# A change to a kernel

A Trainium2 kernel in raw Bass for eight cores. Each change is traced through the code before it is run; then its result is given, and at the end why.

## The inputs

From the reference program:

~~~python
D_MODEL = 1024
BATCH = 4
SEQ = 8192
DEPTH = 1
N_MEM = 256
HEAD_DIM = 64
N_ATTN_HEADS = 8
N_MEM_HEADS = 4
POOL_WINDOWS = (2, 4, 8, 16)
N_POOL_GROUPS = 4
POOL_GROUP_DIM = 64
D_ATTN = N_ATTN_HEADS * HEAD_DIM
D_POOL = N_POOL_GROUPS * POOL_GROUP_DIM
D_XMEM = N_MEM_HEADS * HEAD_DIM
D_MIX = D_ATTN + D_POOL + D_XMEM
D_IN = 3 * D_ATTN + D_POOL + D_XMEM
DILATED = ((128, 1), (512, 4), (2048, 16))
BLK = 128
D_FF = 4 * D_MODEL
EPS = 1e-6
kernel_name = 'hymba_dilated_pool_memory_layer'
def setup_inputs(seed: int = 0) -> dict:
    key = jax.random.key(seed)
    ks = jax.random.split(key, 13)
    def nrm(k, shape, fan_in):
        return jax.random.normal(k, shape, jnp.float32) * (fan_in ** -0.5)
    def gain(k, shape):
        return 1.0 + 0.1 * jax.random.normal(k, shape, jnp.float32)
    return {
        'x': jax.random.normal(ks[0], (BATCH, SEQ, D_MODEL), jnp.float32),
        'mem': jax.random.normal(ks[1], (BATCH, N_MEM, D_MODEL), jnp.float32),
        'g_mix': gain(ks[2], (DEPTH, D_MODEL)),
        'w_in': nrm(ks[3], (DEPTH, D_MODEL, D_IN), D_MODEL),
        'g_mem': gain(ks[4], (DEPTH, D_MODEL)),
        'w_mem_kv': nrm(ks[5], (DEPTH, D_MODEL, 2 * D_XMEM), D_MODEL),
        'w_pool': nrm(ks[6], (DEPTH, N_POOL_GROUPS, POOL_GROUP_DIM, POOL_GROUP_DIM), POOL_GROUP_DIM),
        'pool_scale': gain(ks[7], (DEPTH, D_POOL)),
        'w_out': nrm(ks[8], (DEPTH, D_MIX, D_MODEL), D_MIX),
        'g_ffn': gain(ks[9], (DEPTH, D_MODEL)),
        'w_ff1': nrm(ks[10], (DEPTH, D_MODEL, D_FF), D_MODEL),
        'w_ff2': nrm(ks[11], (DEPTH, D_FF, D_MODEL), D_FF),
        'g_final': gain(ks[12], (D_MODEL,)),
    }
~~~

## The kernel

This version passes the check below. Parts that the changes do not touch are left out, as marked.

~~~python
import numpy as np
from contextlib import ExitStack
import concourse.bass as bass
import concourse.mybir as mybir
from concourse.bass_utils import run_bass_kernel_spmd
F32 = mybir.dt.float32
BF16 = mybir.dt.bfloat16
AF = mybir.ActivationFunctionType
ALU = mybir.AluOpType
D = 1024
SEQ = 8192
NB = 4
TOK = 512
NHALO = 4
# ... lines 15 to 18 left out
P_V, P_K, P_Q, P_UM = 0, 1, 2, 3
# ... lines 20 to 23 left out
NPIECES = 23
G_MIX, G_FFN, G_FIN, G_MEM = 0, 1, 2, 3
# ... lines 26 to 31 left out
class DmaSem:
    __slots__ = ("sem", "val")
    def __init__(self, sem):
        self.sem = sem
        self.val = 0
class Tracker:
    def __init__(self, nc, es):
# ... lines 39 to 41 left out
        self.sem = {k: es.enter_context(nc.semaphore("sem_" + k)) for k in self.eng}
        self.cnt = {k: 0 for k in self.eng}
# ... lines 44 to 46 left out
    def wait(self, e, tok):
        if tok is None:
            return
        sem, val, prod = tok
        if prod == "pe" and e == "pe":
            return
        key = (e, id(sem))
        if self.waited.get(key, 0) >= val:
            return
        self.waited[key] = val
        self.eng[e].wait_ge(sem, val)
# ... lines 58 to 65 left out
    def _post(self, tok, reads, writes):
        for b in reads:
            b.r = [t for t in b.r if t[0] is not tok[0]] + [tok]
        for b in writes:
            b.w = tok
            b.r = []
    def op(self, e, fn, reads=(), writes=(), mark=True):
        self._pre(e, reads, writes)
        ins = fn()
        self.ninst[e] += 1
        if mark:
            self.cnt[e] += 1
            ins.then_inc(self.sem[e], 1)
            tok = (self.sem[e], self.cnt[e], e)
        else:
            tok = (self.sem[e], self.cnt[e] + 1, e)
        self._post(tok, reads, writes)
        return tok
    def dma(self, e, dsem, out, in_, reads=(), writes=(), **kw):
        self._pre(e, reads, writes)
        ins = self.eng[e].dma_start(out=out, in_=in_, **kw)
        self.ninst[e] += 1
        dsem.val += 16
        ins.then_inc(dsem.sem, 16)
        tok = (dsem.sem, dsem.val, "dma")
        self._post(tok, reads, writes)
        return tok
def build_nc(n_own=NOWN, races=False):
    nc = bass.Bass("TRN2", target_bir_lowering=False, **(dict(detect_race_conditions=True) if races else {}))
    NT = NHALO + n_own
    def din(name, shape, dtype=F32):
        return nc.dram_tensor(name, shape, dtype, kind="ExternalInput").ap()
# ... lines 98 to 108 left out
    sc = nc.dram_tensor("wscratch", [NPIECES, 128, 4096], BF16).ap()
    vs = nc.dram_tensor("vscratch", [2, TOK, 768], BF16).ap()
    with ExitStack() as es:
        T = Tracker(nc, es)
        def sb(name, shape, dtype):
            return es.enter_context(nc.sbuf_tensor(name, shape, dtype))
        def psum(name, shape, dtype):
            return es.enter_context(nc.psum_tensor(name, shape, dtype))
        def dsem(name):
            return DmaSem(es.enter_context(nc.semaphore(name)))
# ... lines 119 to 122 left out
        ring_sem = [dsem(f"ringsem{i}") for i in range(NRING)]
        cast_sem = [dsem(f"castsem{i}") for i in range(NRING)]
        wb_sem = [dsem(f"wbsem{i}") for i in range(NRING)]
        KT = sb("KT", [128, 4, KSLOTS * TOK], BF16)
        b_KT = bufs("KT", KSLOTS)
        Vd1 = sb("Vd1", [128, 5, 4 * 192], BF16)
        b_Vd1 = bufs("Vd1_", 5)
# ... lines 130 to 146 left out
        X = [sb(f"X{i}", [128, 8, TOK], F32) for i in range(2)]
        b_X = [bufs(f"X{i}_", 8) for i in range(2)]
        x_sem = {q: [[dsem(f"xsem_{q}{i}_{h}") for h in range(2)] for i in range(3)] for q in ("sp", "pool")}
        out_sem = [[dsem(f"osem{i}_{h}") for h in range(2)] for i in range(2)]
# ... lines 151 to 155 left out
        b_aT = bufs("aT", 16)
        X.append(aT[:].rearrange("p a t -> p (a t)").bitcast(F32).rearrange("p (k t) -> p k t", k=8))
        b_X.append(bufs("X2_", 8))
# ... lines 159 to 164 left out
        val = sb("val", [128, TOK], F32)
        b_den, b_val = bufs("den", 2), bufs("val", 2)
# ... lines 167 to 170 left out
        ACC = [(acc[i], [b_acc[i]]) for i in range(2)]
# ... lines 172 to 179 left out
        gc = sb("gc", [128, 4, 8], F32)
        csm_t = sb("csm_t", [128, 8], F32)
        cpc_t = sb("cpc_t", [128, 2, 16], F32)
        b_g = Buf("g")
        ones = sb("ones", [128, 128], F32)
        ones_b = sb("ones_b", [128, 128], BF16)
        b_ones = Buf("ones")
        mm = [psum(f"mm{i}", [128, 512], F32) for i in range(2)]
        b_mm = bufs("mm", 2)
        scb = [psum(f"sc{i}", [128, 2, 512], F32) for i in range(2)]
        b_sc = bufs("sc", 2)
        ob = [psum(f"ob{i}", [128, 512], F32) for i in range(2)]
        b_ob = bufs("ob", 2)
        b_half = bufs("schalf", 4)
        SC_EARLY = [(scb[i // 2][:, i % 2, :], b_half[i]) for i in range(4)]
        def join_halves():
            for i in range(2):
                for b_ in b_half[2 * i:2 * i + 2]:
                    b_sc[i].r = b_sc[i].r + [t_ for t_ in [b_.w] + b_.r if t_ is not None]
        colr = [sb(f"colr{i}", [128, 4], F32) for i in range(2)]
        b_colr = bufs("colr", 2)
        col_sem = [dsem(f"colsem{i}") for i in range(2)]
        b_scp = bufs("scp", NPIECES)
# ... lines 203 to 209 stand in the diff
        b_gc, b_csm = Buf("gc"), Buf("csm")
        T.dma("act", dsem("gcsem"), gc[:], gcol, writes=[b_gc])
        T.dma("act", dsem("csmsem"), csm_t[:], csm, writes=[b_csm])
        T.op("dve", lambda: nc.vector.memset(ones[:], 1.0 / D), writes=[b_ones])
        T.op("dve", lambda: nc.vector.memset(ones_b[:], 1.0 / D), writes=[b_ones])
        T.op("act", lambda: nc.scalar.activation(out=sq[0][:, 0:1], in_=ones[:, 0:1], func=AF.Square),
             reads=[b_ones], writes=[b_sq[0]])
        T.op("dve", lambda: nc.vector.memset(U[:], 0.0), writes=[b_U])
        T.op("dve", lambda: nc.vector.memset(vmA[:], 1.0), writes=[b_vm])
        def load_x(q, i, src, halves=(0, 1)):
            for h in halves:
                T.dma(q, x_sem[q][i][h], X[i][:, 4 * h:4 * h + 4, :], src[:, 4 * h:4 * h + 4, :],
                      writes=b_X[i][4 * h:4 * h + 4])
        def cast_piece(q_, dsem_, dst, b_dst, idx, wb=None):
            T.dma("pool", dsem_, dst, wall[idx], writes=b_dst)
            if wb is not None:
                T.dma("sp", wb, sc[idx], dst, reads=b_dst, writes=[b_scp[idx]])
        aT_lo = aT[:, 0:8, :].rearrange("p a t -> p (a t)")
        aT_hi = aT[:, 8:16, :].rearrange("p a t -> p (a t)")
        vt = aT_hi[:, 0:3072].rearrange("p (b e) -> p b e", b=4)
        b_vt = bufs("vt", 4)
        q_sem, kvm_sem, mem_sem, c_sem = dsem("qsem"), dsem("kvmsem"), dsem("memsem"), dsem("csem")
        qwb_sem = dsem("qwbsem")
        memf = yT[:].rearrange("p a t -> p (a t)").bitcast(F32).rearrange("p (k t) -> p k t", k=8)
        SLOT = {P_V: 0, P_UM: 1, P_K: 2}
        def load_w(pi):
            T.dma("pool", cast_sem[SLOT[pi]], ring[SLOT[pi]][:], wall[pi], writes=[b_ring[SLOT[pi]]])
        xq_sem = [[dsem(f"xq{i}_{h}") for h in range(4)] for i in range(2)]
        vq_sem, kq_sem = [dsem(f"stv{i}") for i in range(4)], [dsem(f"stk{i}") for i in range(4)]
# ... lines 239 to 248 left out
        def load_quarters(i, src):
            for h in range(4):
                T.dma("sp", xq_sem[i][h], X[i][:, 2 * h:2 * h + 2, :], src[:, 2 * h:2 * h + 2, :],
                      writes=b_X[i][2 * h:2 * h + 2])
        def stage_w(pi, st_, b_st, sems):
            for h in range(4):
                T.dma("sp", sems[h], st_[h][0], wall[pi][:, 1024 * h:1024 * h + 1024], writes=[b_st[h]])
        def cast_w(pi, st_, b_st, h, e):
            out = ring[SLOT[pi]][:, 1024 * h:1024 * h + 1024]
            if e == "act":
                tok = T.op("act", lambda: nc.scalar.copy(out=out, in_=st_[h][0]), reads=[b_st[h]], writes=[b_wq[pi][h]])
            else:
                tok = T.op("dve", lambda: nc.vector.tensor_copy(out=out, in_=st_[h][0]), reads=[b_st[h]],
                           writes=[b_wq[pi][h]])
            for b_ in st_[h][1]:
                b_.r = b_.r + [tok]
            b_ring[SLOT[pi]].w = tok
# ... lines 266 to 276 left out
        T.dma("sp", g_sem, cpc_t[:], cpc)
        b_g.w = (g_sem.sem, g_sem.val, "dma")
        for i in range(3):
            prefill4(i)
        for b in range(4):
            g = (4 * (NHALO - 1) + b) % 5
            T.op("pool", lambda: nc.gpsimd.tensor_copy(
                out=Vd1[:, g, :].rearrange("p (c s d) -> p c s d", c=4, s=3)[:, :, 1, :],
                in_=hv_col.unsqueeze(1).to_broadcast([128, 4, 64])), reads=[b_csm], writes=[b_pre])
        def mem_loads(part):
            if part == 0:
                T.dma("pool", mem_sem, memf, memd, writes=b_yT)
            else:
                T.dma("pool", kvm_sem, aT_hi, wall[P_KVM], writes=b_aT[8:16] + b_X[2])
        def load_q():
            T.dma("pool", q_sem, aT_lo, wall[P_Q], writes=b_aT[0:8] + b_X[2])
        def const_loads():
            T.dma("pool", c_sem, wpool[:], cwpool, writes=[b_wp])
            T.dma("pool", c_sem, E1[:], cE1, writes=[b_E])
            T.dma("pool", c_sem, E16[:], cE16, writes=[b_E16])
            b_wp.w = b_E.w = b_E16.w
        def write_back(pi):
            if pi == P_Q:
                T.dma("sp", qwb_sem, sc[pi], aT_lo, reads=b_aT[0:8], writes=[b_scp[pi]])
            else:
                s_ = SLOT[pi]
                T.dma("sp", wb_sem[s_], sc[pi], ring[s_][:], reads=[b_ring[s_]], writes=[b_scp[pi]])
        seq = [(P_V, 0), (P_UM, 0), (P_K, 0)]
        done = {P_V, P_K, P_UM, P_Q}
# ... lines 306 to 308 left out
        for j in range(NHALO, NT):
            seq += [(P_WOUT, j), (P_WOUT + 1, j)]
            if NHALO < j < NT - 1:
                seq += [(P_V, j), (P_K, j), (P_Q, j), (P_UM, j)]
# ... lines 313 to 316 left out
        def ring_issue():
# ... lines 318 to 322 left out
            if idx in done:
                T.dma("sp", ring_sem[s], ring[s][:], sc[idx], reads=[b_scp[idx]], writes=[b_ring[s]])
                return
            T.dma("pool", cast_sem[s], ring[s][:], wall[idx], writes=[b_ring[s]])
            if turn.get(idx, 0) == j - NHALO:
                done.add(idx)
                T.dma("sp", wb_sem[s], sc[idx], ring[s][:], reads=[b_ring[s]], writes=[b_scp[idx]])
# ... lines 330 to 338 left out
        def next_mm():
            i = cnt["mm"] % 2
            cnt["mm"] += 1
            return mm[i], b_mm[i]
# ... lines 343 to 354 left out
        class LN:
            def __init__(self, x3, b_x, gi, out3, b_out, acc_, n=TOK, early=False):
# ... lines 357 to 359 left out
                self.first = self.terms = None
            def square(self, k):
                i = cnt["sq"] % len(self.sq)
                cnt["sq"] += 1
                s_, bs_ = self.sq[i][0][:, 0:self.n], self.sq[i][1]
                T.op("act", lambda: nc.scalar.activation(out=s_, in_=self.x3[:, k, :], func=AF.Square),
                     reads=[self.b_x[k]], writes=[bs_])
                if k == 0:
                    self.first = (s_, bs_)
                    return
                if k == 1:
                    a_, ba_ = self.first
                    T.op("dve", lambda: nc.vector.tensor_tensor(out=self.acc, in0=a_, in1=s_, op=ALU.add),
                         reads=[ba_, bs_], writes=self.b_acc)
                    return
                T.op("dve", lambda: nc.vector.tensor_tensor(out=self.acc, in0=self.acc, in1=s_, op=ALU.add),
                     reads=[bs_], writes=self.b_acc)
            def splits(self, two):
                (ta, bta), (tb, btb) = [(t_[:, 0:TOK].bitcast(BF16), b_) for t_, b_ in two]
                t = [(ta[:, 0:TOK], bta), (ta[:, TOK:2 * TOK], bta), (tb[:, 0:TOK], btb)]
                def high(i):
                    T.op("act", lambda: nc.scalar.copy(out=t[i][0], in_=self.acc), reads=self.b_acc, writes=[t[i][1]])
                def rest(i):
                    out, b_ = (self.acc, self.b_acc) if i == 0 else (t[2][0], [btb])
                    T.op("dve", lambda: nc.vector.tensor_tensor(out=out, in0=self.acc, in1=t[i][0], op=ALU.subtract),
                         reads=[t[i][1]] + self.b_acc, writes=b_)
# ... lines 386 to 393 stand in the diff
                    mm_ops(m_[:, 0:self.n], bm_, [(ones_b[:], t_, [b_ones, b_]) for t_, b_ in self.terms])
                self.rstd(m_, bm_)
            def rstd(self, m_, bm_):
                T.op("act", lambda: nc.scalar.activation(out=self.acc, in_=m_[:, 0:self.n], func=AF.Ln, bias=EPS),
                     reads=[bm_], writes=self.b_acc)
                T.op("act", lambda: nc.scalar.activation(out=self.acc, in_=self.acc, func=AF.Exp, scale=-0.5),
                     reads=self.b_acc, writes=self.b_acc)
            def gain(self, k, in_place=False):
                g_ = gc[:, self.gi, k:k + 1]
                out, b_ = (self.x3, self.b_x) if in_place else (self.out3, self.b_out)
                if in_place or k % 2 == 0:
                    T.op("act", lambda: nc.scalar.activation(out=out[:, k, :], in_=self.x3[:, k, :], func=AF.Copy, scale=g_),
                         reads=[self.b_x[k], b_gc], writes=[b_[k]])
                else:
                    T.op("dve", lambda: nc.vector.tensor_scalar(out=out[:, k, :], in0=self.x3[:, k, :], scalar1=g_,
                                                                scalar2=None, op0=ALU.mult),
                         reads=[self.b_x[k], b_gc], writes=[b_[k]])
            def scale(self, k):
                e = "pool" if k in (2, 4, 7) else "dve"
                T.op(e, lambda: T.eng[e].tensor_tensor(out=self.x3[:, k, :], in0=self.x3[:, k, :], in1=self.acc, op=ALU.mult),
                     reads=self.b_acc, writes=[self.b_x[k]])
            def norm(self, k):
                T.op("dve", lambda: nc.vector.scalar_tensor_tensor(
                    out=self.out3[:, k, :], in0=self.x3[:, k, :], scalar=gc[:, self.gi, k:k + 1], in1=self.acc,
                    op0=ALU.mult, op1=ALU.mult),
                    reads=[self.b_x[k], b_gc] + self.b_acc, writes=[self.b_out[k]])
# ... lines 420 to 429 left out
        def stage_B(j):
# ... lines 431 to 434 left out
            st = {}
            def take(name, pi):
                if j <= NHALO + 1 and pi == P_Q:
                    st[name] = (aT_lo.rearrange("p (k c) -> p k c", k=8), b_aT[0:8])
                elif j <= NHALO + 1:
                    s = SLOT[pi]
                    st[name] = (ring[s][:].rearrange("p (k c) -> p k c", k=8), [b_ring[s]])
                else:
                    piece, b_ = ring_take(pi)
                    st[name] = (piece[:].rearrange("p (k c) -> p k c", k=8), [b_])
# ... lines 445 to 450 left out
            def usweep(q):
                def f():
                    if q == 0:
                        take("u", P_UM)
                    pk, bp = st["u"]
                    sweep([[(pk[:, k, ol * 128:(ol + 1) * 128], h3[:, k, :], bp + [bh[k]]) for k in range(8)]
                           for ol in range(4)], SC_EARLY, q)
                    if q == 3:
                        for ol in range(4):
                            fevac(P_UM, ol, *SC_EARLY[ol])
                return f
            def halves(one, out):
                def first():
                    st["half"] = one() + next_mm()
                    trip, m_, bm_ = st["half"]
                    mm_ops(m_[:], bm_, trip, 0, 4)
                def second():
                    trip, m_, bm_ = st["half"]
                    mm_ops(m_[:], bm_, trip, 4, 8)
                    out(m_, bm_)
                return [first, second]
# ... lines 472 to 476 left out
            def vhalves(b, last):
                def one():
                    if b == 0:
                        take("v", P_V)
                    pk, bp = st["v"]
# ... lines 482 to 485 left out
            def vevac(b, last, m_, bm_, col=None):
                if j < NHALO - 1:
                    dst, bd = Vd4[:, slot, b, :], [b_Vd4[slot]]
                elif j == NHALO + 1:
                    dst, bd = vt[:, b, :], [b_vt[b]]
                    bd[0].r = bd[0].r + [t_ for a_ in b_aT[8:16] for t_ in a_.r]
                else:
                    g = (4 * j + b) % 5
                    dst, bd = Vd1[:, g, :], [b_Vd1[g]]
                d4 = dst.rearrange("p (c s d) -> p c s d", c=4, s=3)
                m4 = m_.rearrange("p (c s d) -> p c s d", c=4, s=2)
                if col is not None:
                    c_, bc_ = col
                    T.op("act", lambda: nc.scalar.activation(out=d4[:, :, 0::2, :], in_=m4, func=AF.Copy,
                                                             scale=c_[:, b:b + 1]), reads=[bm_, bc_], writes=bd)
                else:
                    evac("dve" if j == NHALO + 1 else "act", d4[:, :, 0::2, :], m4, [bm_], bd)
                if NHALO <= j <= NHALO + 1:
                    T.op("dve", lambda: nc.vector.memset(d4[:, :, 1, :], 1.0), writes=bd)
                if j >= NHALO - 1:
                    w_ = vsw_sem[vq][b]
                    T.wait(vq, b_pre.w)
                    T.dma(vq, w_, vs[j % 2][b * 128:(b + 1) * 128, :], dst,
                          reads=bd, writes=[b_vs[j % 2]] if b == 0 else [])
                    toks.append((w_.sem, w_.val, "dma"))
                if last:
                    if j > NHALO:
                        ring_issue()
                    if NHALO - 1 <= j <= NHALO:
                        read_v()
            def read_v():
                for t_ in toks:
                    T.wait(vq, t_)
# ... lines 519 to 528 stand in the diff
                def one():
                    if name not in st:
                        take(name, pi)
                    pk, bp = st[name]
                    return ([(pk[:, k, ol * 128:(ol + 1) * 128], h3[:, k, :], bp + [bh[k]]) for k in range(8)],)
                def out(m_, bm_):
                    fevac(pi, ol, m_[:], bm_)
                    if last and own and not (j == NHALO or (j == NHALO + 1 and pi == P_Q)):
                        ring_issue()
                return halves(one, out)
            def fgroup(name, pi, ol, last):
                return both(fhalves(name, pi, ol, last))
            def fevac(pi, ol, m_, bm_):
                if pi == P_K:
                    evac("dve" if j == NHALO + 1 else "act", KT[:, ol, slot * TOK:(slot + 1) * TOK], m_, [bm_], [b_KT[slot]])
                elif pi == P_Q:
                    evac("act", Q[:, ol, :].rearrange("p (r c) -> p r c", r=4),
                         m_.rearrange("p (c r) -> p r c", r=4), [bm_], [b_Q[ol]])
                elif ol < 2:
                    evac("act" if j == NHALO else "dve", U[:, ol, 16:16 + TOK], m_, [bm_], [b_U])
                else:
                    evac("dve" if j == NHALO + 1 else "act", QM[:, ol - 2, :].rearrange("p (r c) -> p r c", r=4),
                         m_.rearrange("p (c r) -> p r c", r=4), [bm_], [b_QM[ol - 2]])
            if j < NHALO:
                return vevac
            groups += [vgroup(b, b == 3) for b in range(4)]
            if j == NHALO + 1:
                under = [(0, h_) for b in range(4) for h_ in vhalves(b, b == 3)]
                under += [(4, h_) for ol in range(4) for h_ in fhalves("u", P_UM, ol, ol == 3)]
# ... lines 558 to 564 stand in the diff
            groups += [fgroup("q", P_Q, ol, ol == 3) for ol in range(4)]
            if j > NHALO:
                groups += [fgroup("u", P_UM, ol, ol == 3) for ol in range(4)]
            return groups, read_v
        class Halo:
            def __init__(self, j):
                self.j, self.ln = j, lns[j]
                self.h3, self.bh = hbuf(j)
                self.vevac = stage_B(j)
                self.vb = [(ob[0][:], b_ob[0]), (ob[1][:], b_ob[1]), (mm[1][:], b_mm[1]), (mm[0][:], b_mm[0])]
                self.col = (colr[j % 2], b_colr[j % 2])
                self.raw = j < NHALO - 1
            def chunk(self, k):
                if self.raw:
                    self.ln.gain(k)
                self.ln.square(k)
            def w(self, pi, k):
                s_ = SLOT[pi]
                return (ring[s_][:].rearrange("p (k c) -> p k c", k=8)[:, k, :],
                        [b_wq[pi][k // 2] if self.j == 0 and pi != P_UM else b_ring[s_]])
            def tok(self, t_, b):
                if self.j < NHALO - 1:
                    return t_.rearrange("p (a s) -> p a s", s=4)[:, :, b]
                return t_[:, b * 128:(b + 1) * 128]
# ... lines 589 to 591 left out
            def ksweep(self, q):
                for k in (2 * q, 2 * q + 1):
                    w_, bw = self.w(P_K, k)
                    for ol in range(4):
                        self.one(*SC_EARLY[ol], k, w_[:, ol * 128:(ol + 1) * 128], self.h3[:, k, :], bw)
            def vpart(self, ks, bs):
                for k in ks:
                    w_, bw = self.w(P_V, k)
                    for b in bs:
                        self.one(*self.vb[b], k, self.tok(self.h3[:, k, :], b), w_, bw)
# ... lines 602 to 605 left out
            def stat(self, o_, bo_):
                mm_ops(o_, bo_, [(ones[:], self.ln.acc, [b_ones] + self.ln.b_acc)])
                self.ln.rstd(o_, bo_)
            def kout(self, ol):
                o_, bo_ = SC_EARLY[ol]
# ... lines 611 to 613 left out
                T.op("dve", lambda: nc.vector.tensor_tensor(out=KT[:, ol, self.j * TOK:(self.j + 1) * TOK], in0=self.ln.acc,
                                                            in1=o_, op=ALU.mult),
                     reads=self.ln.b_acc + [bo_], writes=[b_KT[self.j]])
            def column(self):
                c_, bc_ = self.col
                row = self.ln.acc[0:1, :]
                T.dma("act", col_sem[self.j % 2], c_[:], row.rearrange("o (a s) -> o a s", s=4), reads=self.ln.b_acc,
# ... lines 621 to 623 left out
            def margin(self):
                o_, bo_ = SC_EARLY[1]
# ... lines 626 to 632 left out
        def att_batches(j):
            batches = []
            cur, prv = j % KSLOTS, (j - 1) % KSLOTS
            for mp in range(2):
                for kc in range(2):
                    batches.append(dict(
                        qk=[(0, 4, kmT[:, mp, kc * 128:(kc + 1) * 128], QM[:, mp, :])], qk_reads=[b_km, b_QM[mp]],
                        mask=None, pv=[(0, 4, vmA[:, kc, :], None)], v0=mp * 192, pv_reads=[b_vm],
                        first=(kc == 0), last=(kc == 1), post=6 + mp if kc == 1 else None))
            for pr in range(4):
                for bt in range(2):
                    qk, pv, pvr = [], [], []
                    for kb, sec, q0, nq in ((2 * bt - 1, 0, 2 * bt, 1), (2 * bt, 1, 2 * bt, 2),
# ... lines 646 to 649 left out
                        qk.append((sec, nq, KT[:, pr, k0:k0 + 128], qv if nq == 2 else qv[:, 0]))
                        pv.append((sec, nq, Vd1[:, g, :], ("p (r b c) -> p b r c", q0)))
                        pvr.append(b_Vd1[g])
                    batches.append(dict(
# ... lines 654 to 656 left out
                        pv=pv, v0=pr * 192, pv_reads=pvr, first=(bt == 0), last=False, post=None))
                for dl in range(5):
                    slot = (j - dl) % KSLOTS
                    qk, pv = [], []
                    for r in range(4):
                        kv = KT[:, pr, slot * TOK:(slot + 1) * TOK].rearrange("p (a s) -> p a s", s=4)[:, :, r]
                        qk.append((r, 1, kv, Q[:, pr, r * 128:(r + 1) * 128]))
                        pv.append((r, 1, Vd4[:, slot, r, :], ("p (r c) -> p r c", r)))
                    batches.append(dict(
                        qk=qk, qk_reads=[b_KT[slot], b_Q[pr]],
                        mask=(E16[:, 2 * pr:2 * pr + 2, dl, :].unsqueeze(2).to_broadcast([128, 2, 4, 128]), 4),
                        pv=pv, v0=pr * 192, pv_reads=[b_Vd4[slot]], first=False, last=(dl == 4),
                        post=pr if dl == 4 else None))
            return batches
        def front(bt):
            si, pi = cnt["sc"] % 2, cnt["P"] % NPB
            cnt["sc"] += 1
            cnt["P"] += 1
            s_, bs_, P_, bP_ = scb[si], b_sc[si], Pbuf[pi], b_P[pi]
# ... lines 676 to 695 left out
        def back(bt, e="pool"):
            P_, bP_ = bt["P"]
            n = len(bt["pv"])
            for hh in range(2):
                v0 = bt["v0"] + 64 * hh
                for i, (sec, ns, l, oo) in enumerate(bt["pv"]):
# ... lines 702 to 709 left out
                    T.op("pe", lambda: nc.tensor.matmul(o_, lhsT=l[:, v0:v0 + 128], rhs=r_,
                                                        start=(bt["first"] and i == 0),
# ... lines 712 to 716 left out
            for hh in range(2):
# ... lines 718 to 720 left out
                T.op("dve", lambda: nc.vector.tensor_copy(out=val[lo:lo + 64, :], in_=ob[hh][lo:lo + 64, :]),
# ... lines 722 to 724 left out
            T.op(e, lambda: (nc.vector if e == "dve" else nc.gpsimd).tensor_tensor(out=yT[:, ch, :], in0=val[:], in1=den[:],
                                                                                  op=ALU.mult),
                 reads=b_den + b_val, writes=[b_yT[ch]])
        def pool_steps(j):
# ... lines 729 to 733 left out
            def add(out, in0, in1, rd, wr):
                ops.append(lambda: T.op("dve", lambda: nc.vector.tensor_tensor(out=out, in0=in0, in1=in1, op=ALU.add),
                                        reads=rd, writes=wr))
            for ch in range(2):
# ... lines 738 to 746 left out
                if first_own:
                    for s_, bs_, p0 in halves:
                        ops.append(lambda s_=s_, bs_=bs_, p0=p0, ch=ch: T.op(
# ... lines 750 to 753 left out
                for s_, bs_, p0 in halves:
                    ops.append(lambda s_=s_, bs_=bs_, p0=p0, ch=ch, Uc=Uc, inv=inv: T.op(
# ... lines 756 to 761 left out
            ops.append(u_margin)
            def maps():
                s_, bs_ = scb[cnt["sc"] % 2], b_sc[cnt["sc"] % 2]
                cnt["sc"] += 1
# ... lines 766 to 771 left out
            ops.append(maps)
# ... lines 773 to 777 left out
        def stage_I(j):
            xi, bxi = X[j % 2], b_X[j % 2]
            st = {}
            def group(d):
                def f():
                    if d % 4 == 0:
                        piece, b_ = ring_take(P_WOUT + d // 4)
                        st["p"] = (piece[:].rearrange("p (k c) -> p k c", k=8), b_)
                    pk, bp = st["p"]
                    m_, bm_ = next_mm()
# ... lines 788 to 795 left out
        def load_last():
            dst = hT[:].rearrange("p a t -> p (a t)")
            if P_FF2 + 7 in done:
                T.dma("sp", last_sem[0], dst, sc[P_FF2 + 7], reads=[b_scp[P_FF2 + 7]], writes=b_hT)
            else:
                T.dma("pool", kvm_sem, dst, wall[P_FF2 + 7], writes=b_hT)
        PARTS = [(0, 256), (256, 384), (384, 512)]
        b_last = [bufs(f"last{i}_", 8) for i in range(len(PARTS))]
        def stage_K(j, parts=None, raw=None):
            xi, bxi = X[j % 2], b_X[j % 2]
            groups = []
            st = {}
# ... lines 808 to 816 left out
            def ff1(f_):
                unscaled = raw is not None and f_ < raw[3]
                src, bsrc = raw[1:3] if unscaled else (h2T, b_h2T)
                def f():
                    if raw is None or f_ >= 2:
                        release()
                    if f_ % 4 == 0:
                        piece, b_ = ring_take(P_FF1 + f_ // 4)
                        st["p"] = (piece[:].rearrange("p (k c) -> p k c", k=8), b_)
                    pk, bp = st["p"]
                    m_, bm_ = next_mm()
# ... lines 828 to 831 left out
                    else:
                        r_, br_ = R[cnt["rt"] % len(R)]
                        cnt["rt"] += 1
                    T.op("act", lambda: nc.scalar.activation(out=r_, in_=m_[:], func=AF.Relu), reads=[bm_], writes=br_)
                    a_ = f_ % 16
                    def finish():
                        if unscaled:
                            T.op("dve", lambda: nc.vector.tensor_tensor(out=r_, in0=r_, in1=raw[0].acc, op=ALU.mult),
                                 reads=raw[0].b_acc, writes=br_)
                            held.append(lambda: T.op("act", lambda: nc.scalar.activation(
                                out=aT[:, a_, :], in_=r_, func=AF.Square), reads=br_, writes=[b_aT[a_]]))
                            return
                        T.op("dve", lambda: nc.vector.tensor_tensor(out=aT[:, a_, :], in0=r_, in1=r_, op=ALU.mult),
                             reads=br_, writes=[b_aT[a_]])
                    held.append(finish)
# ... lines 847 to 849 left out
            def ff2(h, d, part):
                def f():
                    release()
                    if d % 2 == 0 and part == 0:
                        piece, b_ = ring_take(P_FF2 + 4 * h + d // 2)
                        st["p"] = (piece[:].rearrange("p (f c) -> p f c", f=16), b_)
                    pf, bp = st["p"]
                    if part == 0:
                        st["m"] = next_mm()
                    m_, bm_ = st["m"]
                    c0 = (d % 2) * 128
                    mm_ops(m_[:], bm_, [(pf[:, f_, c0:c0 + 128], aT[:, f_, :], [bp, b_aT[f_]]) for f_ in range(16)],
# ... lines 862 to 868 left out
            def ff2_part(part, d, lo, hi):
                def f():
                    release()
                    if part == 0 and d % 2 == 0:
                        if d == 6:
                            st[6] = (hT[:].rearrange("p a t -> p (a t)"), b_hT)
                        else:
                            piece, b_ = ring_take(P_FF2 + 4 + d // 2)
                            st[d] = (piece[:], [b_])
                    pf, bp = st[d - d % 2]
                    pf = pf.rearrange("p (f c) -> p f c", f=16)
                    m_, bm_ = next_mm()
                    c0 = (d % 2) * 128
                    mm_ops(m_[:, 0:hi - lo], bm_, [(pf[:, f_, c0:c0 + 128], aT[:, f_, lo:hi], bp + [b_aT[f_]])
                                                   for f_ in range(16)])
                    T.op("dve", lambda: nc.vector.tensor_tensor(out=xi[:, d, lo:hi], in0=xi[:, d, lo:hi],
                                                                in1=m_[:, 0:hi - lo], op=ALU.add),
                         reads=[bm_], writes=[b_last[part][d]])
                return f
            for h in range(2):
                groups += [ff1(16 * h + i) for i in range(16)]
                if h == 1 and parts:
                    groups += [ff2_part(i, d, lo, hi) for i, (lo, hi) in enumerate(parts) for d in range(8)]
                else:
                    groups += [ff2(h, d, p_) for d in range(8) for p_ in range(2)]
            return groups
        def store(j, h):
            i = j % 2
            T.dma("pool", out_sem[i][h], outd[j - NHALO][:, 4 * h:4 * h + 4, :], X[i][:, 4 * h:4 * h + 4, :],
                  reads=b_X[i][4 * h:4 * h + 4])
        def run(groups, side):
            side = sorted(side, key=lambda t: t[0])
            p = 0
            for s, g in enumerate(groups):
                while p < len(side) and side[p][0] <= s:
                    side[p][1]()
                    p += 1
                g()
# ... lines 907 to 915 stand in the diff
            out = []
            bts = att_batches(j)
            for i in range(0, len(bts), 2):
                p0, a, b = at + pitch * i, bts[i], bts[i + 1]
                out.append((p0, lambda a=a: front(a)))
                out.append((p0, lambda b=b: front(b)))
                out.append((p0 + 2, lambda a=a: back(a)))
                out.append((p0 + (3 if a["post"] is None else 4), lambda b=b: back(b)))
            return out
        def att_over(j, groups):
            bts = att_batches(j)
            n = len(bts)
            npost = sum(1 for b in bts[:n - 1] if b["post"] is not None)
            left = list(groups)
            out = 0
            spare = len(left) - 2 * npost
            used = 0
            def fill(m):
                for _ in range(m):
                    if left:
                        need, h_ = left.pop(0)
                        assert out >= need, (out, need)
                        h_()
            kept = []
            for i in range(0, n + 2, 2):
# ... lines 941 to 948 left out
                if i >= 2:
                    a, b = bts[i - 2:i]
                    back(a)
                    if a["post"] is not None:
                        fill(2)
                        if i < n and b["post"] is None:
                            kept.append(b)
# ... lines 956 to 960 left out
        def mem_groups():
            pk = aT_hi.rearrange("p (k c) -> p k c", k=8)
# ... lines 963 to 967 left out
            ln = LN(memf, b_yT, G_MEM, MemOut(), b_mT, (val, b_val), n=256, early=True)
            def kgroup(mp):
                m_, bm_ = next_mm()
                mm_ops(m_[:, 0:256], bm_, [(pk[:, k, mp * 128:(mp + 1) * 128], mT[k], b_aT[8:16] + [b_mT[k]])
                                           for k in range(8)])
                evac("act", kmT[:, mp, :], m_[:, 0:256], [bm_], [b_km])
            def vgroup(kc):
                m_, bm_ = next_mm()
                mm_ops(m_[:, 0:256], bm_, [(mT[k][:, kc * 128:(kc + 1) * 128], pk[:, k, 256:512], b_aT[8:16] + [b_mT[k]])
# ... lines 977 to 979 left out
            return ln, [lambda: kgroup(0), lambda: kgroup(1), lambda: vgroup(0), lambda: vgroup(1)]
        lns = [stage_A(j) for j in range(NHALO + 2)]
        def squares(ln, at, d, lo=0, hi=8):
            return [(at + d * (k - lo), lambda k=k: ln.square(k)) for k in range(lo, hi)]
        def norms(ln, at, d):
            return [(at + d * k, lambda k=k: ln.norm(k)) for k in range(8)]
# ... lines 986 to 1003 left out
        t0.stat(*M0)
        cast_w(P_V, st_V, b_stV, 3, "dve")
        t0.column()
        for ol in range(4):
# ... lines 1008 to 1014 left out
        def side_stat(ln):
            o_, bo_ = SC_EARLY[0]
            mm_ops(o_, bo_, [(ones[:], ln.acc, [b_ones] + ln.b_acc)])
            ln.rstd(o_, bo_)
# ... lines 1019 to 1023 left out
        t.stat(*M0)
        t.column()
        t.ksweep(3)
        for ol in range(4):
# ... lines 1028 to 1040 left out
        t.stat(*M0)
# ... lines 1042 to 1048 left out
        for ol in range(4):
# ... lines 1050 to 1052 left out
        side_stat(nx.ln)
        for k in range(8):
            nx.ln.norm(k)
# ... lines 1056 to 1060 left out
        t, nx = H[3], lns[NHALO]
        for b in (3, 0, 1, 2):
            H[2].vout(b)
        for q in range(4):
            t.ksweep(q)
        for k in range(8):
            nx.square(k)
            if k == 3:
                t.kout(0)
                t.kout(1)
        t.kout(2)
        t.kout(3)
        for q in range(4):
            t.vsweep(q)
        side_stat(nx)
        t.margin()
        for k in range(8):
            nx.norm(k)
        t.vrest()
        if n_own > 1:
            T.wait("sp", b_ring[SLOT[P_UM]].w)
            load_x("sp", xbuf(5), xh[5])
        for b in range(4):
            H[NHALO - 1].vout(b)
        j = NHALO
        two = n_own > 1
# ... lines 1087 to 1095 stand in the diff
        load_x("pool", j % 2, xr[0])
        if j + 2 < NT:
            load_x("pool", (j + 1) % 2, xh[j + 2])
# ... lines 1099 to 1105 stand in the diff
                ring_issue()
            att_over(j, [])
            tail = []
        fin = None
        last_sem = [dsem(f"lastsem{k}") for k in range(8)]
        for j in range(NHALO, NT):
            last = j + 1 == NT
            ln2 = LN(X[j % 2], b_X[j % 2], G_FFN, h2T, b_h2T, ACC[0])
# ... lines 1114 to 1134 stand in the diff
            if j + 2 < NT and not first:
                side += [(23.4, lambda j=j: load_x("pool", (j + 1) % 2, xh[j + 2]))]
            if nb is not None:
                side += [(23.3, nb[1])]
            run(groups, side)
            fin = LN(X[j % 2], b_X[j % 2], G_FIN, X[j % 2], b_X[j % 2], ACC[1])
            side = [] if last else [(50 + 2 * d + 0.5, lambda d=d: fin.square(d)) for d in range(8)]
            if not last:
                side += att_side(j + 1, 1.76, 4) if first else att_side(j + 1, 1.875)
                pst = pool_steps(j + 1)
                side += [(17 + i, f) for i, f in enumerate(pst[:-1])] + [(38.6 if first else 36.9, pst[-1])]
                if j + 2 < NT:
                    a2 = stage_A(j + 2)
                    side += ln_side(a2, 10 if first else 6.2, 2, 33.5, 35.2, 1.2)
                    side += list(zip((24, 25, 26, 28), a2.splits(SQ)))
                side += [(at, lambda j=j, h=h: load_x("pool", (j + 1) % 2, xr[j + 1 - NHALO], (h,))) for h, at in ((0, 41), (1, 53.4))]
            if first or last:
                side += [(1.5, ln2.stat)] + [(2.4 + 0.6 * k, lambda k=k: ln2.norm(k)) for k in range(8)]
            if last:
                xl = X[j % 2]
                def split():
                    for b_ in b_last:
                        for d in range(8):
                            b_[d].w, b_[d].r = b_X[j % 2][d].w, list(b_X[j % 2][d].r)
                side += [(47.9, split)]
                tail_out = []
                for i, (lo, hi) in enumerate(PARTS):
                    a_ = (acc[1][:, lo:hi], [Buf(f"acclast{i}")])
                    a_[1][0].r = list(b_acc[1].r)
                    fl = LN(xl[:, :, lo:hi], b_last[i], G_FIN, None, None, a_, n=hi - lo, early=True)
                    side += [(48 + 8 * i + d + 1, lambda d=d, fl=fl: fl.square(d))
                             for d in range(8 if i + 1 < len(PARTS) else 7)]
                    side += [(48 + 8 * i + d + 1.1, lambda d=d, fl=fl: fl.gain(d, True)) for d in range(8)]
                    def put(n_, k, i=i, lo=lo, hi=hi):
                        T.dma("sp" if n_ % 2 == 0 or i + 1 < len(PARTS) else "act", last_sem[k], outd[n_own - 1][:, k, lo:hi], xl[:, k, lo:hi],
                              reads=[b_last[i][k]])
                    if i + 1 == len(PARTS):
                        end = {}
                        def square7(fl=fl):
                            i_ = cnt["sq"] % len(fl.sq)
                            cnt["sq"] += 1
# ... lines 1176 to 1178 left out
                        def stat7(fl=fl):
                            m_, bm_ = next_mm()
# ... lines 1181 to 1183 left out
                        def finish(k0, k1, q, sem, fl=fl, i=i, lo=lo, hi=hi):
# ... lines 1185 to 1188 left out
                            T.dma(q, sem, outd[n_own - 1][:, k0:k1, lo:hi], xl[:, k0:k1, lo:hi], reads=fl.b_x[k0:k1])
                        side.append((48 + 8 * i + 8, square7))
                        tail_out = [stat7] + [lambda a_=a_: finish(*a_) for a_ in (
# ... lines 1192 to 1194 left out
                    outs = [fl.stat] + [lambda k=k, fl=fl: fl.scale(k) for k in order]
                    outs += [lambda n_=n_, k=k, put=put: put(n_, k) for n_, k in enumerate(order)]
                    at = 48 + 8 * i + 10
                    side += [(at, outs[0])] + [(at + 0.5 + 0.7 * n_, f) for n_, f in enumerate(outs[1:9])]
                    side += [(at + 2.5 + 0.7 * n_, f) for n_, f in enumerate(outs[9:])]
                if f_ is not None:
                    side += [(8, f_.stat)] + [(9.5 + k, lambda k=k, f_=f_: f_.norm(k)) for k in range(8)]
                    side += [(14, lambda j=j: store(j - 1, 0)), (18, lambda j=j: store(j - 1, 1))]
            if last:
                side += [(33, load_last)]
                run(stage_K(j, PARTS, raw=(ln2, hT, b_hT, 8)), side)
            else:
                run(stage_K(j, raw=(ln2, hT, b_hT, 8) if first else None), side)
        for f in tail_out:
            f()
        for d_ in last_sem:
            nc.sync.wait_ge(d_.sem, d_.val)
        for i in range(2):
            for h in range(2):
                nc.sync.wait_ge(out_sem[i][h].sem, out_sem[i][h].val)
        for d_ in wb_sem + [qwb_sem]:
            nc.sync.wait_ge(d_.sem, d_.val)
# ... lines 1217 to 1251 left out
def _prepare_inputs(x, mem, g_mix, w_in, g_mem, w_mem_kv, w_pool, pool_scale, w_out, g_ffn, w_ff1, w_ff2, g_final):
# ... lines 1253 to 1260 left out
    wall[P_Q], wall[P_K], wall[P_V], wall[P_UM] = [piece_k(wi[:, 512 * i:512 * i + 512]) for i in range(4)]
# ... lines 1262 to 1279 left out
    for core in range(8):
# ... lines 1281 to 1298 left out
        m.update(xh=_feature_major(xh, False), xr=_feature_major(xh[NHALO * TOK:], True),
                 memd=np.ascontiguousarray(mem[b].reshape(256, 8, 128).transpose(2, 1, 0)), csm=csm, cpc=cpc)
        in_maps.append(m)
# ... lines 1302 to 1311 left out
    for core in range(8):
# ... lines 1313 to 1315 left out
~~~

## The check

Each version is built for the chip and then run in the instruction-level simulator with its race detector on. The run must end, and the outputs must be finite and agree with the reference within bounds. A version can fail by a data race, a semaphore race, a deadlock, NaN or inf, wrong values, a read of memory that it has not written, or a refusal by the build. The simulator fills memory that was never written with NaN and refuses most reads of bytes that still belong to an earlier tile.

## Change 1, to the kernel above

~~~diff
--- before.py
+++ after.py
@@ -203,7 +203,6 @@
         b_vs = bufs("vs", 2)
         vsw_sem = {q: [dsem(f"vsw_{q}{i}") for i in range(4)] for q in ("sp", "pool")}
         vsr_sem = {q: [dsem(f"vsr_{q}{i}") for i in range(2)] for q in ("sp", "pool")}
-        vsr1_sem = dsem("vsrnat")
         hv_col = csm_t[:, 0:1]
         cnt = dict(mm=0, sq=0, sc=0, P=0, rt=0)
         g_sem = dsem("gsem")
@@ -386,8 +385,12 @@
                     if i == 1:
                         self.terms = t
                 return [lambda: high(0), lambda: rest(0), lambda: high(1), lambda: rest(1)]
-            def stat(self):
-                m_, bm_ = next_mm()
+            def stat_sc(self):
+                i = cnt["sc"] % 2
+                cnt["sc"] += 1
+                self.stat((scb[i][:, 0, :], b_sc[i]))
+            def stat(self, bank=None):
+                m_, bm_ = bank or next_mm()
                 if self.terms is None:
                     mm_ops(m_[:, 0:self.n], bm_, [(ones[:], self.acc, [b_ones] + self.b_acc)])
                 else:
@@ -519,10 +522,13 @@
                 T.dma(vq, vsr_sem[vq][j % 2], Vd4[:, slot, :, :].rearrange("p r e -> p (r e)"),
                       vs[j % 2].rearrange("(c r) e -> c (r e)", r=4), reads=[b_vs[j % 2]], writes=[b_Vd4[slot]])
                 if j == NHALO + 1:
-                    T.dma(vq, vsr1_sem, Vd1[:, 0:4, :].rearrange("p b e -> p (b e)"), aT_hi[:, 0:3072], reads=b_vt,
-                          writes=b_Vd1[0:4])
                     for a_ in b_aT[8:16]:
-                        a_.r = a_.r + toks + [(vsr1_sem.sem, vsr1_sem.val, "dma")]
+                        a_.r = a_.r + toks
+            def copy_v(b):
+                tok = T.op("dve", lambda: nc.vector.tensor_copy(out=Vd1[:, b, :], in_=vt[:, b, :]), reads=[b_vt[b]],
+                           writes=[b_Vd1[b]])
+                for a_ in b_aT[8:16]:
+                    a_.r = a_.r + [tok]
             toks = []
             vq = "sp" if j <= NHALO + 1 else "pool"
             def fhalves(name, pi, ol, last):
@@ -558,7 +564,7 @@
                 for name, ol in (("k", 0), ("k", 1), ("q", 0), ("k", 2), ("q", 1), ("k", 3)):
                     first, second = fhalves(name, P_K if name == "k" else P_Q, ol, name == "k" and ol == 3)
                     under += [(0, first), (11 + 7 * ol, second)]
-                return under, [fgroup("q", P_Q, ol, ol == 3) for ol in range(2, 4)], read_v
+                return under, [fgroup("q", P_Q, ol, ol == 3) for ol in range(2, 4)], read_v, copy_v
             if j == NHALO:
                 groups = [usweep(q) for q in range(4)] + groups
             groups += [fgroup("k", P_K, ol, ol == 3) for ol in range(4)]
@@ -907,9 +913,9 @@
             while p < len(side):
                 side[p][1]()
                 p += 1
-        def ln_side(ln, sq0, sqd, st, n0, nd):
+        def ln_side(ln, sq0, sqd, st, n0, nd, stat=None):
             out = [(sq0 + sqd * k, lambda k=k: ln.square(k)) for k in range(8)]
-            out.append((st, ln.stat))
+            out.append((st, stat or ln.stat))
             out += [(n0 + nd * k, lambda k=k: ln.norm(k)) for k in range(8)]
             return out
         def att_side(j, pitch, at=0):
@@ -1087,9 +1093,9 @@
         mln, mg = mem_groups()
         side = [(8, lambda: [T.wait("sp", (T.sem["pe"], T.cnt["pe"], "pe"))]
                  + [write_back(p_) for p_ in (P_V, P_K, P_UM, P_Q)])]
-        side += ln_side(mln, 0, 0.3, 5, 5.2, 0.3)
+        side += ln_side(mln, 0, 0.3, 5, 5.2, 0.3, lambda: mln.stat(SC_EARLY[0]))
         if two:
-            side += ln_side(lns[j + 1], 7, 0.5, 15, 15.3, 0.5)
+            side += ln_side(lns[j + 1], 7, 0.5, 15, 15.3, 0.5, lambda: lns[NHALO + 1].stat(SC_EARLY[0]))
         pst = pool_steps(j)
         side += [(5.5 + 0.6 * i_, f) for i_, f in enumerate(pst[:-1])] + [(16.5, pst[-1])]
         run(stage_B(j)[0] + mg, side)
@@ -1099,7 +1105,7 @@
         join_halves()
         T.wait("pe", b_pre.w)
         if two:
-            under, tail, read_v2 = stage_B(j + 1)
+            under, tail, read_v2, copy_v2 = stage_B(j + 1)
             att_over(j, under)
         else:
             for _ in range(3):
@@ -1114,21 +1120,21 @@
             first = j == NHALO
             nb = None if first or last else stage_B(j + 1)
             groups = (tail[0:1] if first else []) + stage_I(j) + (tail[1:] if first else [] if last else nb[0])
-            if first and two:
-                read_v2()
             f_ = fin
             if first or last:
                 raw2 = LN(X[j % 2], b_X[j % 2], G_FFN, hT, b_hT, ACC[0])
                 o = len(tail[0:1]) if first else 0
                 side = [(o + d + 1.2, lambda d=d: raw2.gain(d)) for d in range(8)]
                 side += [(o + d + 2.3, lambda d=d: ln2.square(d)) for d in range(8)]
+                if first and two:
+                    side += [(o + 1.6 + 1.5 * b, lambda b=b: copy_v2(b)) for b in range(4)] + [(o + 4.1, read_v2)]
             else:
                 side = [(d + 2, lambda d=d: ln2.square(d)) for d in range(8)]
                 if first:
                     side += [(11, ln2.stat)] + [(12 + 0.5 * k, lambda k=k: ln2.norm(k)) for k in range(8)]
                 else:
                     side += list(zip((9.3, 9.8, 10.3, 10.8), ln2.splits(SQ)))
-                    side += [(13, ln2.stat)] + [(13.6 + 0.6 * k, lambda k=k: ln2.norm(k)) for k in range(8)]
+                    side += [(13, ln2.stat_sc)] + [(13.6 + 0.6 * k, lambda k=k: ln2.norm(k)) for k in range(8)]
                 if f_ is not None:
                     side += [(3, f_.stat)] + [(3.5 + k, lambda k=k, f_=f_: f_.norm(k)) for k in range(8)]
                     side += [(7.6, lambda j=j: store(j - 1, 0)), (11.6, lambda j=j: store(j - 1, 1))]
~~~

### Trace

1. The diff in order.
- `vsr1_sem` is removed.
- `LN.stat` gains `bank`. `stat_sc` takes half 0 of `scb[cnt["sc"] % 2]` under `b_sc`.
- `read_v` loses the DMA from `vt` to `Vd1[:, 0:4]`. `copy_v(b)` does one DVE copy per block.
- `stage_B(NHALO + 1)` returns a fourth value, `copy_v`.
- `ln_side` takes an optional `stat`.
- Both statistics beside `stage_B(NHALO)` move from an `mm` bank to `SC_EARLY[0]`.
- The caller unpacks `copy_v2`.
- The copies and `read_v2` become side steps of the first `stage_I`. Steady `ln2.stat` becomes `ln2.stat_sc`.

2. Is any use of a removed name left? The only printed users of `vsr1_sem` were the removed DMA and its token. The only printed unpacking of the NHALO+1 return is changed to four values. This closes.

3. Does `copy_v` hit the right slots? For j = 5, `g = (4*j+b)%5` = (20+b)%5 = b, so blocks 0..3 go to Vd1 slots 0..3, where the DMA put them. Both sides are [128, 768] BF16 in SBUF, legal for DVE. `vt[:, b, :]` has its outer thirds from `vevac` and its middle third from `memset(d4[:, :, 1, :], 1.0)`, both with `writes=bd`, so every byte is written under `b_vt[b]`. This closes.

4. Can a copy overwrite Vd1 while attention of j = 4 reads it? That attention uses g = 15..19 mod 5, all five slots. `att_over(j, under)` emits its reads under `b_Vd1[g]` before `stage_I`, and `copy_v` declares `writes=[b_Vd1[b]]`, so DVE waits for the PE readers. The printed `vevac` reads Vd1 by DMA with `reads=bd`, which is tracked too.

5. Is the source safe until it is copied? With o = 1 the copies stand at 2.6, 4.1, 5.6 and 7.1, and `read_v2` at 5.1. The overlay users of `aT[8:16]` come from `ff1` in `stage_K`, emitted after this `run`. Each copy appends its token to `b_aT[8:16].r`, and `read_v` appends `toks`. Attention of j = 5 is emitted from `att_side` in `stage_K`, after the four `b_Vd1` writes and the Vd4 read-back. This closes.

6. Steady `stat_sc` stands at 13, in `stage_I`. It advances `cnt["sc"]` like `front`, and both name the bank by `b_sc[i]`. `mm_ops` and `rstd` receive the same buffer. The printed `front` captures its own `s_`, so shifted parity does no harm. No accumulation is left open in that bank. This closes.

7. Bank and shape of `SC_EARLY[0]`: it is `scb[0][:, 0, :]`, 512 fp32 = 2 KiB, one bank, under `b_half[0]`. The memory statistic uses 256 columns and the other 512. Both fit.

8. Does the memory statistic at 5 break the u accumulation? Groups 0..3 are `usweep(0..3)`. At q = 3 all four halves are evacuated under `b_half`. Position 5 runs before group 5, so the matmul waits for the evacuation of half 0. This closes.

9. The same bank has a second name, `b_sc[0]`. Who uses it before `join_halves()`? The printed call stands after `run(stage_B(j)[0] + mg, side)`. The side list holds `pool_steps(j)`, whose `maps` takes `s_, bs_ = scb[cnt["sc"] % 2], b_sc[cnt["sc"] % 2]`. No printed line raises `cnt["sc"]` before that run, so it is 0 and `maps` gets `scb[0]` under `b_sc[0]`. Nothing joins `b_half[0]` to it before then in printed code.

10. What ordered the old use? The u evacuations of `scb[0]` write U, the pool sums on DVE read U, and the `maps` matmuls need those sums. That data chain covered the alias without a tracked dependency. The memory statistic at 5 is covered too: its norms at 5.2 and on make DVE wait for the ACT `Exp`, and the in-order DVE queue places later pool sums behind them.

11. Does the chain cover the second statistic, at 15? The groups are 4 u + 4 v + 4 k + 4 q + 4 memory = 20. `pst[:-1]` stands at 5.5 + 0.6i. Six running sums, four first-own steps, four half steps and `u_margin` would make 15 steps, the last at 13.9. The inner lines are left out, so this count is an estimate. A step would need i = 17 (15.7) to fall behind the first norm at 15.3.

12. Emission near `maps`, if it is `pst[-1]` at 16.5:
- before group 15: PE statistic matmul into `scb[0][:, 0, :]`, ACT `Ln` reading it, ACT `Exp`;
- group 15 (q3) on an `mm` bank;
- norms at 15.3 and 15.8, group 16 (`kgroup(0)`), norm at 16.3;
- `maps` before group 17: PE writes `scb[0]`.

The `Ln` read is recorded on `b_half[0]` only.

13. Does PE learn of that `Ln` another way? Group 15 needs the evacuation of group 13's bank and group 16 that of group 14's, both ACT operations emitted before `Ln`. The statistic no longer takes an `mm` bank, so it cannot force a later one. `kgroup(0)` reads `mT`, whose norms end at 7.3. The norms at 15.3 and later write the next h buffer, which PE reads only from `att_over` on. With the estimated count, the sums that `maps` reads carry DVE values older than those norms. No printed wait makes PE wait for `Ln`.

14. If `maps` is instead an earlier step with something after it, the order turns round. The statistic at 15 writes the bank under `b_half[0]` without waiting for the evacuation recorded on `b_sc[0]`. The alias is untracked there also.

15. The Trainium skill page on PSUM says that TensorE writing while ScalarE reads the same bank and quadrant is a collision, and that the hardware does not arbitrate. The page on the architecture says that engines are ordered only by semaphores. PE being two groups further along is no ordering.

16. Weighing. The V copies, the read-back and `stat_sc` close. The remaining place is `SC_EARLY[0]` at 15 against `maps` on `scb[0]`: two names for one bank before the join. The hidden body of `pool_steps` could still supply an order, which leaves some room for a pass. The forecast is an unordered PE write against an ACT read in PSUM, found by the race detector.

Verdict before the run: it fails with a data race (chance of passing: 37 in 100).

### Result

The version failed with a data race.

~~~text
PsumBankConflict: PSUM bank conflict (core 0): PE WRITE(sc0) and the earlier Activation READ(sc0) both use PSUM bank 2, partitions 0-31, and nothing orders them: the earlier instruction is Activation instruction #128 and engine PE is only synchronized with Activation instructions through #127.
Prior Instruction I-1248 : ACT Activation out=[dt.float32@acc1_set:[[512, 128], [1, 512]]] in=[dt.float32@sc0_set:[[1024, 128], [1, 512]], 0.000001, 1, 0] func=ActivationFunctionType.Ln  update:S[sem_act]++1
Current Instruction I-1282 :  PE Matmult out=[dt.float32@sc0_set:[[1024, 128], [1, 512]]] in=[dt.bfloat16@dT_set:[[1024, 128], [1, 512]], dt.bfloat16@wpool_set:[[256, 128], [1, 128]]] start_tensor_calc=True stop_tensor_calc=True tile_size=(128, 128) tile_position=(0, 0)  update:S[sem_pe]++1
~~~

## Trying a fix

Steps 12 and 13 found it: Activation #128 is the `Ln` of the statistic at 15, recorded on `b_half[0]`. The `maps` matmul I-1282 writes `sc0` under `b_sc[0]`, with PE synchronized only through #127. Joining directly after both `SC_EARLY[0]` statistics supplies the missing wait.

~~~diff
--- before.py
+++ after.py
@@ -1094,7 +1094,7 @@
         side = [(8, lambda: [T.wait("sp", (T.sem["pe"], T.cnt["pe"], "pe"))]
                  + [write_back(p_) for p_ in (P_V, P_K, P_UM, P_Q)])]
-        side += ln_side(mln, 0, 0.3, 5, 5.2, 0.3, lambda: mln.stat(SC_EARLY[0]))
+        side += ln_side(mln, 0, 0.3, 5, 5.2, 0.3, lambda: [mln.stat(SC_EARLY[0]), join_halves()])
         if two:
-            side += ln_side(lns[j + 1], 7, 0.5, 15, 15.3, 0.5, lambda: lns[NHALO + 1].stat(SC_EARLY[0]))
+            side += ln_side(lns[j + 1], 7, 0.5, 15, 15.3, 0.5, lambda: [lns[NHALO + 1].stat(SC_EARLY[0]), join_halves()])
         pst = pool_steps(j)
         side += [(5.5 + 0.6 * i_, f) for i_, f in enumerate(pst[:-1])] + [(16.5, pst[-1])]
~~~

The join puts the `Ln` token into `b_sc[0].r` before `maps` is emitted, so its first PE write waits for Activation #128. `Ln` needs only an earlier PE matmul, so no cycle of waits arises. The later join repeats old tokens, which does no harm. The risk is a second fault that this one hid, in the moved V copies, the read-back or `stat_sc`; steps 3 to 6 found those closed. Chance of passing: 87 in 100.

The patched version passed the check.

The run confirms that the join gives `maps` its missing wait and that nothing else fails in the check; the patched version was not run on a chip. It cures the fault. It gives up only the overlap of `maps` with that `Ln`, which the shared bank forbids. The other tokens that the join puts into `b_sc[0].r` hold `maps` no further: the memory statistic's `Ln` and the evacuation of half 1 are ACT operations issued before that `Ln`, PE's own tokens are skipped by `wait`, and the tokens of halves 2 and 3 go to `b_sc[1]`. The body of `_pre`, which turns the tokens into waits, is among the left-out lines, so that part rests on the run. The join at 5 was not tested alone. The forecast's "`Ln` needs only an earlier PE matmul" is false: it also overwrites `self.acc`, under `self.b_acc`, whose earlier users it awaits. All were issued before it, so no cycle arises.

## Why change 1 failed

The deciding rule is that two engines on one bank and quadrant need an order. The message states it. Before the change the statistic took a bank from `next_mm()`, tracked as `b_mm`, so `maps` shared no bank with it. The skill page on PSUM says that a collision raises an error and can return wrong data, so a run on a chip risks both if the accesses overlap. Such an overlap was not run.

The trace in hindsight. The forecast was right, and for the real cause. Steps 9, 12 and 13 decided it.

Step 6 is false in "stands at 13, in `stage_I`". `stage_I` has 8 groups (two `P_WOUT` pieces of 4), so position 13 falls among the groups of `stage_B(j + 1)`, before its second k group. Its conclusion stands.

Step 11 guessed the count of pool steps, and step 12 guessed that `maps` comes late, both from left-out lines. The message settles that the `maps` matmul follows the `Ln` with no order between them, so the alternative in step 14 did not occur. The patched version keeps the V copies and `stat_sc` that steps 3 to 6 closed, and both statistics stay on `SC_EARLY[0]`.

To carry over. When a change moves a result into a PSUM bank that has two tracking names, list every user of that bank under either name before the point that joins them, and find the wait between each pair on different engines.
